# A change to a kernel

A Trainium2 kernel in Tile. Each change is traced through the code before it is run; then its result is given, and at the end why.

## The reference

~~~python
import jax, jax.numpy as jnp
from jax import lax
import numpy as np
D_MODEL = 2048
BATCH = 1
SEQ = 256
DEPTH = 1
CHUNK = 64
Q_BLOCK = 128
D_CONV = D_MODEL // 2
CONV_GROUPS = 8
CONV_K = 3
QK_NOPE = 128
QK_ROPE = 64
V_HEAD = 128
MLA_HEADS = (D_MODEL // 2) // V_HEAD
D_ATTN_OUT = MLA_HEADS * V_HEAD
Q_LORA = D_MODEL // 4
KV_LORA = D_MODEL // 4
ROPE_THETA = 10000.0
D_MIX = D_CONV + D_ATTN_OUT
IN_SPLIT_SIZES = (D_CONV, D_CONV, D_CONV, Q_LORA, KV_LORA, QK_ROPE)
IN_COLS = sum(IN_SPLIT_SIZES)
PEER_HEADS = 8
PEER_N_KEYS = 128
PEER_N_EXPERTS = PEER_N_KEYS * PEER_N_KEYS
PEER_QDIM = 256
PEER_TOPK = 16
PEER_TOKEN_BLOCK = 128
N_MOD = 6
EPS = 1e-6
NEG_INF = -1e30
kernel_name = 'hybrid_conv_mla_peer_adaln_block'
def rms_norm(x, g):
    x32 = x.astype(jnp.float32)
    y = x32 * lax.rsqrt(jnp.mean(x32 * x32, axis=-1, keepdims=True) + EPS)
    return (y * g.astype(jnp.float32)).astype(x.dtype)
def group_rms_norm(x, g, n_groups):
    shp = x.shape
    xg = x.reshape(shp[:-1] + (n_groups, shp[-1] // n_groups)).astype(jnp.float32)
    y = xg * lax.rsqrt(jnp.mean(xg * xg, axis=-1, keepdims=True) + EPS)
    return (y.reshape(shp) * g.astype(jnp.float32)).astype(x.dtype)
def rope_tables(seq, dim):
    inv = 1.0 / (ROPE_THETA ** (jnp.arange(0, dim, 2, dtype=jnp.float32) / dim))
    ang = jnp.arange(seq, dtype=jnp.float32)[:, None] * inv[None, :]
    return jnp.cos(ang), jnp.sin(ang)
def apply_rope(x, cos, sin):
    x32 = x.astype(jnp.float32)
    x1, x2 = jnp.split(x32, 2, axis=-1)
    out = jnp.concatenate([x1 * cos - x2 * sin, x2 * cos + x1 * sin], axis=-1)
    return out.astype(x.dtype)
def short_conv_mixer(b_gate, c_gate, h, conv_w):
    z = c_gate * h
    seq = z.shape[1]
    zp = jnp.pad(z, ((0, 0), (CONV_K - 1, 0), (0, 0)))
    y = conv_w[0] * zp[:, 0:seq]
    for k in range(1, CONV_K):
        y = y + conv_w[k] * zp[:, k:k + seq]
    return b_gate * y
def mla_attention(q_lat, kv_lat, k_rope_raw, g_q_lat, w_uq, g_kv_lat, w_ukv):
    bsz, seq, _ = q_lat.shape
    q = (rms_norm(q_lat, g_q_lat) @ w_uq).reshape(bsz, seq, MLA_HEADS, QK_NOPE + QK_ROPE)
    q_nope, q_rope = q[..., :QK_NOPE], q[..., QK_NOPE:]
    kv = (rms_norm(kv_lat, g_kv_lat) @ w_ukv).reshape(bsz, seq, MLA_HEADS, QK_NOPE + V_HEAD)
    k_nope, v = kv[..., :QK_NOPE], kv[..., QK_NOPE:]
    cos, sin = rope_tables(seq, QK_ROPE)
    q_rope = apply_rope(q_rope, cos[None, :, None, :], sin[None, :, None, :])
    k_rope = apply_rope(k_rope_raw, cos[None], sin[None])
    scale = (QK_NOPE + QK_ROPE) ** -0.5
    chunk_id = jnp.arange(seq) // CHUNK
    outs = []
    for blk in range(seq // Q_BLOCK):
        q0, q1 = blk * Q_BLOCK, (blk + 1) * Q_BLOCK
        s = (jnp.einsum('bqhd,bkhd->bhqk', q_nope[:, q0:q1], k_nope[:, :q1])
             + jnp.einsum('bqhr,bkr->bhqk', q_rope[:, q0:q1], k_rope[:, :q1])).astype(jnp.float32) * scale
        mask = chunk_id[None, :q1] <= chunk_id[q0:q1, None]
        s = jnp.where(mask, s, NEG_INF)
        p = jax.nn.softmax(s, axis=-1).astype(v.dtype)
        outs.append(jnp.einsum('bhqk,bkhd->bqhd', p, v[:, :q1]))
    o = jnp.concatenate(outs, axis=1)
    return o.reshape(bsz, seq, D_ATTN_OUT)
def peer_ffn(h, w_q, sub_keys, u_tab, v_tab):
    bsz, seq, d = h.shape
    q = (h @ w_q).reshape(bsz, seq, PEER_HEADS, 2, PEER_QDIM // 2)
    scores = jnp.einsum('bshpd,hpnd->bshpn', q, sub_keys).astype(jnp.float32)
    top_v, top_i = lax.top_k(scores, PEER_TOPK)
    cand = top_v[..., 0, :, None] + top_v[..., 1, None, :]
    cand = cand.reshape(bsz, seq, PEER_HEADS, PEER_TOPK * PEER_TOPK)
    best_v, best_i = lax.top_k(cand, PEER_TOPK)
    i1 = jnp.take_along_axis(top_i[..., 0, :], best_i // PEER_TOPK, axis=-1)
    i2 = jnp.take_along_axis(top_i[..., 1, :], best_i % PEER_TOPK, axis=-1)
    expert = i1 * PEER_N_KEYS + i2
    gate = jax.nn.softmax(best_v, axis=-1).astype(h.dtype)
    n_sel = PEER_HEADS * PEER_TOPK
    n_blk = (bsz * seq) // PEER_TOKEN_BLOCK
    hb = h.reshape(n_blk, PEER_TOKEN_BLOCK, d)
    eb = expert.reshape(n_blk, PEER_TOKEN_BLOCK, n_sel)
    gb = gate.reshape(n_blk, PEER_TOKEN_BLOCK, n_sel)
    def token_block(args):
        hx, ids, g = args
        u = u_tab[ids]
        a = jnp.einsum('td,tnd->tn', hx, u)
        act = jax.nn.gelu(a, approximate=False) * g
        return jnp.einsum('tn,tnd->td', act, v_tab[ids])
    out = lax.map(token_block, (hb, eb, gb))
    return out.reshape(bsz, seq, d)
def setup_inputs(seed: int = 0) -> dict:
    key = jax.random.key(seed)
    ks = jax.random.split(key, 20)
    f32 = jnp.float32
    nrm = lambda k, shape, s: jax.random.normal(k, shape, f32) * s
    gain = lambda k, shape: 1.0 + 0.02 * jax.random.normal(k, shape, f32)
    L = DEPTH
    return {
        'x': jax.random.normal(ks[0], (BATCH, SEQ, D_MODEL), f32),
        'c': jax.random.normal(ks[1], (BATCH, D_MODEL), f32),
        'w_ada': nrm(ks[2], (L, D_MODEL, N_MOD * D_MODEL), 0.5 * D_MODEL ** -0.5),
        'b_ada': nrm(ks[3], (L, N_MOD * D_MODEL), 0.02),
        'g_norm_mix': gain(ks[4], (L, D_MODEL)),
        'w_in': nrm(ks[5], (L, D_MODEL, IN_COLS), D_MODEL ** -0.5),
        'conv_w': nrm(ks[6], (L, CONV_K, D_CONV), CONV_K ** -0.5),
        'g_q_lat': gain(ks[7], (L, Q_LORA)),
        'w_uq': nrm(ks[8], (L, Q_LORA, MLA_HEADS * (QK_NOPE + QK_ROPE)), Q_LORA ** -0.5),
        'g_kv_lat': gain(ks[9], (L, KV_LORA)),
        'w_ukv': nrm(ks[10], (L, KV_LORA, MLA_HEADS * (QK_NOPE + V_HEAD)), KV_LORA ** -0.5),
        'g_out_conv': gain(ks[11], (L, D_CONV)),
        'g_out_attn': gain(ks[12], (L, D_ATTN_OUT)),
        'w_out': nrm(ks[13], (L, D_MIX, D_MODEL), D_MIX ** -0.5),
        'g_norm_ffn': gain(ks[14], (L, D_MODEL)),
        'peer_w_q': nrm(ks[15], (L, D_MODEL, PEER_HEADS * PEER_QDIM), D_MODEL ** -0.5),
        'peer_sub_keys': nrm(ks[16], (L, PEER_HEADS, 2, PEER_N_KEYS, PEER_QDIM // 2), (PEER_QDIM // 2) ** -0.5),
        'peer_u': nrm(ks[17], (L, PEER_N_EXPERTS, D_MODEL), D_MODEL ** -0.5),
        'peer_v': nrm(ks[18], (L, PEER_N_EXPERTS, D_MODEL), PEER_HEADS ** -0.5),
        'g_final': gain(ks[19], (D_MODEL,)),
    }
def reference(x, c, w_ada, b_ada, g_norm_mix, w_in, conv_w, g_q_lat, w_uq, g_kv_lat, w_ukv,
              g_out_conv, g_out_attn, w_out, g_norm_ffn, peer_w_q, peer_sub_keys, peer_u, peer_v, g_final):
    split_at = np.cumsum(IN_SPLIT_SIZES)[:-1].tolist()
    c_act = jax.nn.silu(c)
    for l in range(DEPTH):
        mod = c_act @ w_ada[l] + b_ada[l]
        sh_m, sc_m, gt_m, sh_f, sc_f, gt_f = [m[:, None, :] for m in jnp.split(mod, N_MOD, axis=-1)]
        h = rms_norm(x, g_norm_mix[l]) * (1 + sc_m) + sh_m
        proj = h @ w_in[l]
        b_g, c_g, h_c, q_lat, kv_lat, k_rope_raw = jnp.split(proj, split_at, axis=-1)
        conv_out = short_conv_mixer(b_g, c_g, h_c, conv_w[l])
        attn_out = mla_attention(q_lat, kv_lat, k_rope_raw, g_q_lat[l], w_uq[l],
                                 g_kv_lat[l], w_ukv[l])
        merged = jnp.concatenate([group_rms_norm(conv_out, g_out_conv[l], CONV_GROUPS),
                                  group_rms_norm(attn_out, g_out_attn[l], MLA_HEADS)], axis=-1)
        x = x + gt_m * (merged @ w_out[l])
        h2 = rms_norm(x, g_norm_ffn[l]) * (1 + sc_f) + sh_f
        x = x + gt_f * peer_ffn(h2, peer_w_q[l], peer_sub_keys[l], peer_u[l], peer_v[l])
    return rms_norm(x, g_final)
_drawn_inputs = setup_inputs
def setup_inputs(seed=0):
    import zlib
    import numpy as np
    out = dict(_drawn_inputs(seed))
    spreads = {}
    factors = {'g_norm_mix': 6.227,
     'g_q_lat': 8.0,
     'g_kv_lat': 8.0,
     'g_out_conv': 53.746,
     'g_out_attn': 21.419,
     'g_norm_ffn': 24.758,
     'g_final': 24.733}
    for name, (base, spread) in spreads.items():
        noise = np.random.default_rng([zlib.crc32(name.encode()), seed]).standard_normal(out[name].shape)
        drawn = base * np.exp(spread * noise) if base else spread * noise
        out[name] = __import__('jax').numpy.asarray(drawn.astype(out[name].dtype))
    for name, factor in factors.items():
        out[name] = (out[name] * factor).astype(out[name].dtype)
    return out
~~~

## The kernel

This version passes the check below. Parts that the changes do not touch are left out, as marked.

~~~python
from contextlib import ExitStack
import numpy as np
import concourse.bass as bass
import concourse.tile as tile
from concourse import mybir
from concourse._compat import with_exitstack
F32 = mybir.dt.float32
F32R = mybir.dt.float32r
BF = mybir.dt.bfloat16
U32 = mybir.dt.uint32
I32 = mybir.dt.int32
AF = mybir.ActivationFunctionType
ALU = mybir.AluOpType
AX = mybir.AxisListType
PSUM = bass.MemoryType.PSUM
DRAM = bass.MemoryType.DRAM
D = 2048
T = 256
NC_ = D // 128
EPS = 1e-6
NEG = -1e30
HEADS = 8
PHEADS = 8
TOPK = 16
NBLK = 128
UPART = 64
WRAW = 3
ARBUFS = 0
S2BUFS = 7
SIDE = 3.3
HPP = 60
HPU = 100
HPV = 0
T0_TO = 80
T1_FROM = 28
T1_TO = 109
SORT_FROM = 82
SORT_SIDE = 2.2
TAIL = 2
AHEAD = 6
LATE = 4
ADA_STEPS = (3, 3, 2)
ADA_LAST = (0, 1, 1)
PACE = (48 - sum(ADA_LAST)) / 43.0
ADA_PE = (2, 3, 6, 7, 10, 13)
ABLK = 8
TB = 16
VEC = {}
# ... lines 49 to 53 left out
NVEC = _off
class Halves:
    def __init__(self, parts):
        self.parts = parts
    def __getitem__(self, key):
        return self.parts[key[1] // 8][:, key[1] % 8]
def AGENDA(attend, conv_norm):
    return {
        3: [lambda: attend(0, 0)],
        5: [lambda: attend(1, 0)],
        7: [lambda: attend(1, 2)],
        9: [lambda: attend(0, 4)],
        11: [lambda: attend(1, 4)],
        13: [lambda: attend(1, 6)],
        15: [lambda: conv_norm(0, 4, "cn0")],
        17: [lambda: conv_norm(4, 2, "cn1")],
    }
# ... lines 71 to 93 left out
):
    nc = tc.nc
    V, S, PE = nc.vector, nc.scalar, nc.tensor
    cst = ctx.enter_context(tc.tile_pool(name="cst", bufs=1))
    wp = ctx.enter_context(tc.tile_pool(name="wp", bufs=2))
    psp = ctx.enter_context(tc.tile_pool(name="psp", bufs=8, space=PSUM))
    drp = ctx.enter_context(tc.tile_pool(name="drp", bufs=1, space=DRAM))
    gd = drp.tile([T // TB, 128, 128, TB], F32, name="gd")
    xd = drp.tile([2, 128, 2048], F32, name="xd")
    actd = drp.tile([NBLK * 128, T], F32, name="actd")
    def ps_tile(name):
        return psp.tile([128, 512], F32, tag="ps", name=name)
    ident = cst.tile([128, 128], F32, name="ident")
    ones = cst.tile([128, 128], F32, name="ones")
    V.memset(ones, 1.0)
    iota = cst.tile([128, 128], F32, name="iota")
    nc.gpsimd.iota(iota, pattern=[[1, 128]], base=0, channel_multiplier=0,
                   allow_small_or_imprecise_dtypes=True)
    pidx = cst.tile([128, 1], F32, name="pidx")
    nc.gpsimd.iota(pidx, pattern=[[0, 1]], base=0, channel_multiplier=1,
                   allow_small_or_imprecise_dtypes=True)
    modc = cst.tile([128, 5, 16], F32, name="modc")
    cact = cst.tile([128, 16], F32, name="cact")
    def load_raw(src, name):
        raw = wp.tile([128, 2048], F32, tag="wraw", name=name, bufs=WRAW)
        nc.sync.dma_start(raw, src)
        return raw
    def load_split(src, name, hp=HPP, alloc=None):
        raw = load_raw(src, "r" + name)
        with tc.high_priority(offset=hp):
            if alloc is not None:
                hi, lo = alloc("h" + name), alloc("l" + name)
            else:
                hi = wp.tile([128, 2048], F32R, tag="whi", name="h" + name)
                lo = wp.tile([128, 2048], F32R, tag="wlo", name="l" + name)
            S.activation(hi, raw, AF.Copy)
            V.tensor_tensor(lo, raw, hi.bitcast(F32), ALU.subtract)
        return hi, lo
    def split_to(src, hi, lo):
        S.activation(hi, src, AF.Copy)
        V.tensor_tensor(lo, src, hi.bitcast(F32), ALU.subtract)
    def mm3(dst, w, rhs, ncx, woff=0, sets=None):
        whi, wlo = w
        rhi, rlo = rhs
        sets = sets or (tuple(range(ncx)),)
        for cs in sets:
            for c in cs:
                sl = slice((woff + c) * 128, (woff + c + 1) * 128)
                PE.matmul(dst, lhsT=whi[:, sl], rhs=rhi[:, c], start=(c == sets[0][0]), stop=False)
                PE.matmul(dst, lhsT=whi[:, sl], rhs=rlo[:, c], start=False, stop=False)
            for c in cs:
                sl = slice((woff + c) * 128, (woff + c + 1) * 128)
                PE.matmul(dst, lhsT=wlo[:, sl], rhs=rhi[:, c], start=False, stop=(c == sets[-1][-1]))
    def rstd_of(pool, tag, ss, n, shape, name, bufs):
        def mk(k):
            return pool.tile(shape, F32, tag=tag, name=f"{name}{k}", bufs=bufs)
        v = mk("v")
        V.tensor_scalar(v, ss, 1.0 / n, EPS, ALU.mult, ALU.add)
        r = mk("r")
        S.activation(r, v, AF.Sqrt)
        V.reciprocal(r, r)
        V.scalar_tensor_tensor(v, v, -0.5, r, ALU.mult, ALU.mult)
        V.tensor_tensor(v, v, r, ALU.mult)
        V.scalar_tensor_tensor(r, v, 1.5, r, ALU.add, ALU.mult)
        return r
    def ada_acc(acc, m, k, pool=None):
        if pool is None:
            raw = load_raw(w_ada[m - 2, k], f"ada{m}_{k}")
        else:
            raw = pool.tile([128, 2048], F32, tag="ar", name=f"ada{m}_{k}", bufs=ARBUFS)
            nc.sync.dma_start(raw, w_ada[m - 2, k])
        if k == 0:
            V.tensor_scalar(acc, raw, cact[:, 0:1], None, ALU.mult)
        else:
            V.scalar_tensor_tensor(acc, raw, cact[:, k:k + 1], acc, ALU.mult, ALU.add)
    with tc.tile_pool(name="pre", bufs=1) as pre:
        def s2(name):
            return pre.tile([128, 512], F32, tag="s2", name=name, bufs=S2BUFS)
        def t8(name, dt=F32, shape=(128, 8, 256)):
            return pre.tile(list(shape), dt, tag="t8", name=name, bufs=6)
        vec = pre.tile([128, NVEC], F32, name="vec")
        nc.sync.dma_start(vec, vecs)
        nc.sync.dma_start(ident, c_mats[:, 0])
        perm = pre.tile([128, 128], F32, name="perm")
        zsel = pre.tile([128, 31], F32, name="zsel")
        V.memset(zsel, 0.0)
        V.memset(zsel[:, 15:16], 1.0)
        def vcol(name, i):
            o = VEC[name] + i
            return vec[:, o:o + 1]
        xt = pre.tile([128, 16, 256], F32, name="xt")
        for i in range(2):
            nc.sync.dma_start(xt[:, 8 * i:8 * i + 8], xT[:, 8 * i:8 * i + 8])
        rope_t = pre.tile([128, 2, 256], F32, name="rope_t")
        mask_t = pre.tile([128, 2, 512], F32, name="mask_t")
# ... lines 189 to 194 left out
        def spawn(gen):
            pending.append(gen)
            step(gen)
        def step(gen):
            if next(gen, StopIteration) is StopIteration:
                pending.remove(gen)
        def tick():
            for gen in list(pending):
                step(gen)
        def drain():
            while pending:
                tick()
        def ada_finish(m, acc):
            p = ps_tile(f"adaps{m}")
            for j in range(16):
                PE.matmul(p[:16, :128], lhsT=zsel[:, 15 - j:31 - j], rhs=acc[:, j * 128:(j + 1) * 128],
                          start=(j == 0), stop=(j == 15))
            row = s2(f"adarow{m}")
            V.tensor_copy(row[:16, :128], p[:16, :128])
            yield
            PE.transpose(p[:, 256:272], row[:16, :128], ident[:16, :16])
            ada_cols(m, 0, p[:, 256:272])
        def ada_cols(m, c0, src):
            n = src.shape[-1]
            b = VEC["b_ada"] + 16 * m + c0
            dst = modc[:, m, c0:c0 + n]
            V.tensor_tensor(dst, src, vec[:, b:b + n], ALU.add)
            if m in (1, 4):
                g = VEC["g_norm_mix" if m == 1 else "g_norm_ffn"] + c0
                V.scalar_tensor_tensor(dst, dst, 1.0, vec[:, g:g + n], ALU.add, ALU.mult)
        def ada_stream(ms):
            for m in ms:
                acc = t8(f"acc{m}", shape=(128, 2048))
                for k in range(16):
                    ada_acc(acc, m, k, pre if ARBUFS else None)
                    if k == 15:
                        spawn(ada_finish(m, acc))
                    yield
        def small(name, n):
            return pre.tile([128, n], F32, tag="sm", name=name, bufs=6)
        def ss_cols(dst, sq, i):
            for tt in range(2):
                PE.matmul(dst[:, 2 * i + tt:2 * i + tt + 1], lhsT=sq[:, tt * 128:(tt + 1) * 128],
                          rhs=ones[:, 0:1], start=True, stop=True)
        def rstd_cols(ps, k, n, nm):
            v = small(nm + "v", 8)[:, :k]
            V.tensor_scalar(v, ps[:, :k], 1.0 / n, EPS, ALU.mult, ALU.add)
            r = small(nm + "r", 8)[:, :k]
            S.activation(r, v, AF.Sqrt)
            V.reciprocal(r, r)
            V.scalar_tensor_tensor(v, v, -0.5, r, ALU.mult, ALU.mult)
            V.tensor_tensor(v, v, r, ALU.mult)
            V.scalar_tensor_tensor(r, v, 1.5, r, ALU.add, ALU.mult)
            return r
        def rstd_bc(r, cols, nm):
            pb = ps_tile(nm)
            for i, c in enumerate(cols):
                PE.matmul(pb[:, i * 128:(i + 1) * 128], lhsT=r[:, c:c + 1].to_broadcast([128, 128]),
                          rhs=ident, start=True, stop=True)
            return pb
        def big(tag, name, dt=F32R, shape=(128, 16, 256)):
            return cst.tile(list(shape), dt, tag=tag, name=name)
        def shift_split(src, shift, hi, lo):
            S.activation(hi, src, AF.Identity, bias=shift)
            V.scalar_tensor_tensor(lo, src, shift, hi.bitcast(F32), ALU.add, ALU.subtract)
# ... lines 260 to 270 left out
        r0 = pre.tile([128, 256], F32, name="r0")
# ... lines 272 to 274 left out
        def feed(x):
            tick()
            pace[0] += x
            while pace[0] >= 1.0:
                pace[0] -= 1.0
                next(ada, None)
# ... lines 281 to 284 left out
        def ada_q(q):
            for m in (1, 0):
# ... lines 287 to 314 left out
                yield
        def proj(src, nt, rhs, nm, sets=None):
            w = load_split(src[nt], f"{nm}{nt}")
            p = ps_tile(f"p{nm}{nt}")
            mm3(p[:, :256], w, rhs, 16, sets=sets)
            feed(PACE)
            return p[:, :256]
# ... lines 322 to 324 left out
        krT = pre.tile([128, 256], F32, name="krT")
        kr2 = pre.tile([128, 2, 256], F32, name="kr2")
        V.memset(kr2, 0.0)
        qrT = pre.tile([128, 4, 256], F32, name="qrT")
# ... lines 329 to 351 left out
        def rope(dst, raw, nm, after=None):
            yield
            sw = ps_tile(nm + "sw")
            PE.matmul(sw[:, :256], lhsT=perm, rhs=raw, start=True, stop=True)
            t2 = s2(nm + "t2")
            V.tensor_tensor(t2[:, :256], sw[:, :256], rope_t[:, 1], ALU.mult)
            V.tensor_tensor(dst, raw, rope_t[:, 0], ALU.mult)
            V.tensor_tensor(dst, dst, t2[:, :256], ALU.add)
            if after is not None:
                after()
        def kr_place():
            for i in range(2):
                V.tensor_copy(kr2[64 * i:64 * i + 64, i], krT[64 * i:64 * i + 64])
        mgs = {}
        def mg_conv():
            if 0 not in mgs:
                mgs[0] = (t8("mg0hi", F32R), t8("mg0lo", F32R))
            return mgs[0]
# ... lines 370 to 393 left out
        def wtile(nt):
            for gen in agenda.pop(tiles_done[0], ()):
                spawn(gen())
            tiles_done[0] += 1
            return proj(w_in, nt, h, "win")
# ... lines 399 to 427 left out
        def uk_tile(j):
            w = load_split(w_ukv[j], f"wuk{j}")
            for n2 in range(2):
                p = ps_tile(f"puk{j}_{n2}")
                pv = p.rearrange("p (n t) -> p n t", n=2)
                for i in range(2):
                    mm3(pv[:, i], w, (lathi[:, 4:8], latlo[:, 4:8]), 4, woff=(2 * n2 + i) * 4)
                i0 = 4 * j + 2 * n2
                S.activation(knT[:, i0:i0 + 2], pv, AF.Copy)
            feed(PACE)
# ... lines 438 to 451 left out
        ATT_SCALE = float(192 ** -0.5)
        def attend(qt, h0):
            nk = qt + 1
            kv = 128 * nk
            G = 4 // nk
# ... lines 457 to 467 left out
            st = pre.tile([128, 3, 4], F32, tag="st", name=nm + "st", bufs=3)
# ... lines 469 to 514 left out
        def pin_nt(i):
            return pin[i // 2][:, (i % 2) * 256:(i % 2) * 256 + 256]
        def after_in0(g):
            tick()
            if g < 2:
                for c in range(2):
                    i = 4 * g + 2 * c
                    S.activation(lat[:, i:i + 2], pin[i // 2].rearrange("p (c t) -> p c t", c=2), AF.Copy)
                spawn(lat_chain(g, ("g_q_lat", "g_kv_lat")[g]))
            else:
                kraw = s2("kraw")
                S.activation(kraw[:, :256], pin_nt(8), AF.Copy)
                spawn(rope(krT, kraw[:, :256], "kr", kr_place))
        for _ in ada_q(0):
# ... lines 529 to 568 left out
        vt = pre.tile([128, 2, 1024], F32, tag="t8", name="vt", bufs=6)
# ... lines 570 to 584 left out
        def wout_evict(dt, p):
            V.scalar_tensor_tensor(xt[:, dt], p, modc[:, 2, dt:dt + 1], xt[:, dt], ALU.mult, ALU.add)
            sq = s2(f"x1sq{dt}")
            S.activation(sq[:, :256], xt[:, dt], AF.Square)
            if dt == 0:
                V.tensor_copy(sacc1[:, :256], sq[:, :256])
            else:
                V.tensor_tensor(sacc1[:, :256], sacc1[:, :256], sq[:, :256], ALU.add)
        def wout_scale(dt):
            S.activation(xs1[:, dt], xt[:, dt], AF.Copy, scale=modc[:, 4, dt:dt + 1])
# ... lines 595 to 621 left out
        for _ in ada:
# ... lines 623 to 633 left out
        for tt in range(2):
            x1 = t8(f"x1_{tt}", shape=(128, 2048))
            for d4 in range(4):
                p = ps_tile(f"x1p{tt}_{d4}")
                for j in range(4):
                    PE.transpose(p[:, j * 128:(j + 1) * 128],
                                 xt[:, 4 * d4 + j, tt * 128:(tt + 1) * 128], ident)
                S.activation(x1[:, d4 * 512:(d4 + 1) * 512], p, AF.Copy)
            S.dma_start(xd[tt], x1)
    ap_ = ctx.enter_context(tc.tile_pool(name="ap", bufs=1))
    gp = ctx.enter_context(tc.tile_pool(name="gp", bufs=2))
    sp = ctx.enter_context(tc.tile_pool(name="sp", bufs=1))
    def a8(name, shape=(128, 8, 256), dt=F32):
        return ap_.tile(list(shape), dt, tag="A", name=name, bufs=UPART // ABLK)
    def g8(name, shape, dt=F32):
        return gp.tile(list(shape), dt, tag="G", name=name)
    keyT = a8("keyT", (128, 16, 128))
    S.dma_start(keyT, keys)
    qT = [a8(f"qT{i}") for i in range(2)]
    sc = [a8(f"sc{i}", (128, 16, 128)) for i in range(2)]
    tks = a8("tks", (128, 2048))
    svs = [tks[:, i * 256:(i + 1) * 256].rearrange("p (h k) -> p h k", k=16) for i in range(2)]
    sis = [tks[:, 512 + i * 256:768 + i * 256].bitcast(U32).rearrange("p (h k) -> p h k", k=16)
           for i in range(2)]
    sifs = [tks[:, 1024 + i * 256:1280 + i * 256].rearrange("p (h k) -> p h k", k=16) for i in range(2)]
    def m1(name, dt=F32):
        return sp.tile([128, 256], dt, tag="m1", name=name, bufs=5)
    def e2(name):
        return sp.tile([128, 512], F32, tag="e2", name=name, bufs=4)
    def top16(dv, di, s_, tmp):
        V.max(dv[:, 0:8], s_)
        V.max_index(di[:, 0:8], dv[:, 0:8], s_)
        V.match_replace(tmp, dv[:, 0:8], s_, -3.0e38)
        V.max(dv[:, 8:16], tmp)
        V.max_index(di[:, 8:16], dv[:, 8:16], tmp)
    def key_scores(q4):
        for tt in range(2):
            ps = ps_tile(f"psc{q4}_{tt}")
            for j in range(4):
                hp = 4 * q4 + j
                PE.matmul(ps[:, j * 128:(j + 1) * 128],
                          lhsT=qT[hp // 8][:, hp % 8, tt * 128:(tt + 1) * 128], rhs=keyT[:, hp],
                          start=True, stop=True)
            S.activation(sc[tt][:, 4 * q4:4 * q4 + 4].rearrange("p a b -> p (a b)"), ps, AF.Copy)
    def key_topk(q4):
        for tt in range(2):
            for hp in range(4 * q4, 4 * q4 + 4):
                top16(svs[tt][:, hp], sis[tt][:, hp], sc[tt][:, hp], e2(f"tmp{tt}_{hp}")[:, :128])
    for nt in range(16):
        w = load_split(w_q[nt], f"wq{nt}")
        p = ps_tile(f"pq{nt}")
        mm3(p[:, :256], w, h2, 16)
        S.activation(qT[nt // 8][:, nt % 8], p[:, :256], AF.Copy)
        if nt % 4 == 0 and nt:
            key_scores(nt // 4 - 1)
        if nt % 4 == 1 and nt > 1:
            key_topk(nt // 4 - 1)
    i1T, i2T, gT = [m1(n) for n in ("i1T", "i2T", "gT")]
    work = cst.tile([128, 4096], F32, tag="T2", name="work")
    gmax = [work[:, 2048 + 128 * i:2176 + 128 * i] for i in range(2)]
    stages = {}
    def oh_make(tt, q):
        ohs = []
        for j in range(2):
            oh = e2(f"oh{tt}_{q}_{j}").rearrange("p (j a i) -> p j a i", j=2, a=2)
            for jj in range(2):
                t = tt * 128 + q * 4 + 2 * j + jj
                V.tensor_scalar(oh[:, jj, 0], iota, i2T[:, t:t + 1], None, ALU.is_equal)
                V.tensor_scalar(oh[:, jj, 1], iota, i1T[:, t:t + 1], gT[:, t:t + 1],
                                ALU.is_equal, ALU.mult)
            ohs.append(oh)
        return ohs
    def oh_use(tt, q, ohs):
        tb, qq = divmod(q, TB // 4)
        if qq == 0:
            stages[tt, tb] = g8(f"stage{tt}_{tb}", (128, 128, TB))
        stage = stages[tt, tb]
        p = ps_tile(f"gps{tt}_{q}")
        for j in range(4):
            oh = ohs[j // 2]
            PE.matmul(p[:, j * 128:(j + 1) * 128], lhsT=oh[:, j % 2, 0], rhs=oh[:, j % 2, 1],
                      start=True, stop=True)
        S.activation(stage[:, :, qq * 4:(qq + 1) * 4].rearrange("p i t -> p t i"),
                     p.rearrange("p (t i) -> p t i", t=4), AF.Copy)
        if qq == TB // 4 - 1:
            S.dma_start(gd[tt * (128 // TB) + tb], stage)
            if tb == 0:
                V.tensor_reduce(gmax[tt], stage, AX.X, ALU.max)
            else:
                mx = e2(f"mx{tt}_{tb}")[:, :128]
                V.tensor_reduce(mx, stage, AX.X, ALU.max)
                V.tensor_tensor(gmax[tt], gmax[tt], mx, ALU.max)
    def side_steps():
        key_scores(3)
        yield 0.5
        key_topk(3)
        yield 8.0
        held = None
        for tt in range(2):
            V.tensor_copy(sifs[tt], sis[tt])
            tk = sp.tile([128, 2048], F32, tag="tk", name=f"tk{tt}")
            cand = g8(f"cand{tt}", (128, 8, 16, 16))
            svv = svs[tt].rearrange("p (h two) k -> p h two k", two=2)
            sfv = sifs[tt].rearrange("p (h two) k -> p h two k", two=2)
            V.tensor_tensor(cand, svv[:, :, 0].unsqueeze(3).to_broadcast([128, 8, 16, 16]),
                            svv[:, :, 1].unsqueeze(2).to_broadcast([128, 8, 16, 16]), ALU.add)
            yield 2.7
            bv = tk[:, 768:896].rearrange("p (h k) -> p h k", k=16)
# ... lines 742 to 772 left out
            for i in range(3):
                PE.transpose(pt[:, i * 128:(i + 1) * 128], sel[:, i].rearrange("p h k -> p (h k)"), ident)
            ts_ = slice(tt * 128, (tt + 1) * 128)
            V.tensor_copy(i1T[:, ts_], pt[:, 0:128])
            V.tensor_copy(i2T[:, ts_], pt[:, 128:256])
            V.tensor_copy(gT[:, ts_], pt[:, 256:384])
            yield 1.0
            for q in range(32):
                ohs = oh_make(tt, q)
                if held is not None:
                    oh_use(*held)
                held = (tt, q, ohs)
                yield 1.8
        oh_use(*held)
        yield 0.1
    def gtf_steps(acc):
        for k in range(16):
            ada_acc(acc, 5, k)
            yield
    def gtf_finish(acc):
        bt = g8("bt", (128, 2048))
        nc.gpsimd.dma_start(bt, b_gtf.partition_broadcast(128))
        for j in range(4):
            p = ps_tile(f"gtfp{j}")
            sl = slice(j * 512, (j + 1) * 512)
            PE.matmul(p, lhsT=ones, rhs=acc[:, sl], start=True, stop=True)
            V.tensor_tensor(acc[:, sl], p, bt[:, sl], ALU.add)
    perm = cst.tile([128, 128], U32, name="perm_idx")
    miss = cst.tile([128, 1], I32, name="miss")
    def sort_steps():
# ... lines 803 to 805 left out
        for tt in range(2):
# ... lines 807 to 823 left out
        PE.matmul(pr, lhsT=tri, rhs=cls.rearrange("p c i -> p (c i)"), start=True, stop=False,
                  skip_group_check=True)
# ... lines 826 to 839 left out
        plo = work[:, 1024:1280].rearrange("p (c i) -> p c i", c=2)
        V.tensor_copy(plo[:, 0], ri)
        V.tensor_copy(plo[:, 1], rj)
        lim = work[:, 1416:1420]
        V.tensor_scalar(lim[:, 0:1], tot[:, 4:5], -1.0, 128.0 * T1_FROM, ALU.mult, ALU.add)
        V.tensor_tensor(lim[:, 1:2], tot[:, 4:5], tot[:, 5:6], ALU.add)
        V.tensor_tensor(lim[:, 2:3], lim[:, 1:2], tot[:, 6:7], ALU.add)
        V.tensor_single_scalar(lim[:, 1:2], lim[:, 1:2], -128.0 * T0_TO, ALU.add)
        V.tensor_single_scalar(lim[:, 2:3], lim[:, 2:3], -128.0 * T1_TO, ALU.add)
        V.tensor_reduce(lim[:, 3:4], lim[:, 0:3], AX.X, ALU.max)
        V.tensor_single_scalar(lim[:, 3:4], lim[:, 3:4], 0.0, ALU.is_gt)
        V.tensor_copy(miss, lim[:, 3:4])
        yield 5.0
        pi = ps_tile("inv")
        for ch in range(8):
            isl = slice(ch * 16, (ch + 1) * 16)
            oh = a8(f"sl{ch}", (128, 2, 16, 128), BF)
            vals = a8(f"sv{ch}", (128, 16, 2, 128), BF)
            it = iota.unsqueeze(1).to_broadcast([128, 16, 128])
            for i in range(2):
                V.tensor_tensor(oh[:, i], it, plo[:, i, isl].unsqueeze(2).to_broadcast([128, 16, 128]),
                                ALU.is_equal)
                yield 2.4
            V.tensor_scalar(vals[:, :, 0], oh[:, 1], pidx, None, ALU.mult)
            V.tensor_tensor(vals[:, :, 1], oh[:, 1], iota[:, isl].unsqueeze(2).to_broadcast([128, 16, 128]),
                            ALU.mult)
            yield 4.4
            for i in range(16):
                PE.matmul(pi[:, :256], lhsT=oh[:, 0, i], rhs=vals[:, i].rearrange("p a b -> p (a b)"),
                          start=(ch == 0 and i == 0), stop=(ch == 7 and i == 15))
        pf = work[:, 1280:1408]
        V.tensor_copy(pf, pi[:, 0:128])
        V.scalar_tensor_tensor(pf, pi[:, 128:256], 128.0, pf, ALU.mult, ALU.add)
        V.tensor_copy(perm, pf)
        yield 1.0
    side = side_steps()
    budget = 0.0
    def pay(x):
        nonlocal budget
        budget += x
        while budget > 0:
            st = next(side, None)
            if st is None:
                break
            budget -= st
    ab = []
    def weigh(k, n=ABLK):
        gg = g8(f"gg{k}", (128, T // TB, ABLK, TB))
        nc.gpsimd.tensor_copy(gg[0:1, 0, 0, 0:1], ab[(i1 - 1) // ABLK][0:1, (i1 - 1) % ABLK, 0:1])
        nc.gpsimd.dma_start(gg, gd[:, :, k * ABLK:(k + 1) * ABLK, :].rearrange("tb p i t -> p tb i t"))
        av = ab[k].rearrange("p i (a t) -> p i a t", t=TB)
        gv = gg.rearrange("p a i t -> p i a t")
        (V if n < ABLK else nc.gpsimd).tensor_tensor(av[:, :n], av[:, :n], gv[:, :n], ALU.mult)
        put(k, n)
        return av, gv
    def put(k, n):
        nc.gpsimd.dma_start(actd[k * ABLK * 128:(k * ABLK + n) * 128].rearrange("(i p) t -> p i t", p=128), ab[k][:, :n])
    zero = e2("zero")
    V.memset(zero, 0.0)
    S.dma_start(actd[(NBLK - TAIL) * 128:].rearrange("(i p) t -> p i t", p=128),
                zero.rearrange("p (i t) -> p i t", i=TAIL))
    for i1 in range(NBLK):
        if i1 % ABLK == 0:
            ab.append(a8(f"A{i1}"))
        w = load_split(peer_u[i1], f"u{i1}", HPU)
        p = ps_tile(f"pu{i1}")
        mm3(p[:, :256], w, h2, 16)
        S.activation(ab[-1][:, i1 % ABLK], p[:, :256], AF.Gelu)
        if i1 < UPART:
            pay(SIDE)
            continue
        if i1 == UPART:
            for _ in side:
                pass
            gtf = sp.tile([128, 2048], F32, tag="tk", name="gtf")
            gts = gtf_steps(gtf)
            side = sort_steps()
            budget = 0.0
        if i1 % 4 == 0 and (i1 - UPART) // 4 < NBLK // ABLK - 1:
            weigh((i1 - UPART) // 4)
        if i1 == NBLK - TAIL - 1:
            last = weigh(i1 // ABLK, ABLK - TAIL)
        if i1 >= NBLK - TAIL:
            r = i1 % ABLK
            V.tensor_tensor(last[0][:, r], last[0][:, r], last[1][:, r], ALU.mult)
        if i1 >= SORT_FROM:
            pay(SORT_SIDE)
        if i1 % 3 == 2:
            next(gts, None)
        if i1 == NBLK - 10:
            for _ in gts:
                pass
            gtf_finish(gtf)
    for _ in side:
# ... lines 934 to 936 left out
    def index(b):
        return bass.IndirectOffsetOnAxis(ap=perm[:, b:b + 1], axis=0)
    def v_raw(b, name):
        raw = a8(f"rv{name}", (128, 2048))
        if b >= 0:
            nc.gpsimd.indirect_dma_start(raw, None, v_rows, index(b))
        else:
            nc.sync.dma_start(raw, peer_v[NBLK + b])
        return raw
    turn = [0]
    def hi_lo(name):
        k = turn[0]
        turn[0] += 1
        if k % 4 < 2:
            return [wp.tile([128, 2048], F32R, tag="w" + x, name=f"{x[0]}v{name}") for x in ("hi", "lo")]
        return spare[:, k % 2], cst.tile([128, 2048], F32R, tag="T3" + "ab"[k % 2], name=f"lv{name}")
    def v_block(raw, w, av, mm, tts, start=(), stop=()):
        hi, lo = w
        with tc.high_priority(offset=HPV):
            S.activation(hi, raw, AF.Copy)
            V.tensor_tensor(lo, raw, hi.bitcast(F32), ALU.subtract)
        mh, ml = mm
        cs = slice(tts[0] * 128, (tts[-1] + 1) * 128)
        split_to(av[:, cs], mh[:, cs], ml[:, cs])
        for tt in tts:
            tsl = slice(tt * 128, (tt + 1) * 128)
            terms = list(enumerate(((mh, hi), (mh, lo), (ml, hi))))
            order = [(t, d4) for t in terms for d4 in range(4)]
            if tt in stop:
                order = [(t, d4) for d4 in range(4) for t in terms]
            for (i, (lhs, rhs)), d4 in order:
                PE.matmul(po[tt * 4 + d4], lhsT=lhs[:, tsl], rhs=rhs[:, d4 * 512:(d4 + 1) * 512],
                          start=(tt in start and i == 0), stop=(tt in stop and i == 2))
    units = []
    rest = []
    for b in range(NBLK):
        tts = [b < T0_TO, T1_FROM <= b < T1_TO]
        units.append((b, [tt for tt in range(2) if tts[tt]]))
        rest.append((b, [tt for tt in range(2) if not tts[tt]]))
    both = [u for u in units if len(u[1]) == 2]
    ones_ = [u for u in units if len(u[1]) == 1]
    rest = [u for u in rest if u[1]]
    main = []
    late = ones_[-LATE:]
    ones_ = ones_[:-LATE]
    while both or ones_:
        if ones_:
            main.append(ones_.pop(0))
        if both:
            main.append(both.pop(0))
    main += late
    tails = [v_raw(i - TAIL, f"d{i}") for i in range(TAIL)]
    raws, ms = [], []
    def fetch_raw(n):
        if n < len(main):
            raws.append(v_raw(main[n][0], f"{main[n][0]}"))
    def fetch_m(n):
        if n < len(main):
            if n % 8 == 0:
                ms.append(g8(f"mc{n}", (128, 8, 256)))
            nc.gpsimd.indirect_dma_start(ms[-1][:, n % 8], None, actd[:, :], index(main[n][0]))
    for n in range(AHEAD - TAIL):
# ... lines 999 to 1001 left out
    spare = None
    for i in range(TAIL):
        v_block(tails[i], hi_lo(f"d{i}"), ab[-1][:, ABLK - TAIL + i],
                [m1(f"m{x}d{i}", F32R) for x in "hl"], (0, 1), start=(0, 1) if i == 0 else ())
    final = {}
    for n, (b, tts) in enumerate(main):
        for tt in tts:
            final[tt] = n
    spare = cst.tile([128, 2, 2048], F32R, tag="T1", name="hvs")
    gfin = oacc = None
    for n, (b, tts) in enumerate(main):
        for k in ((AHEAD - TAIL + n * 2, AHEAD - TAIL + n * 2 + 1) if n < TAIL else (n + AHEAD,)):
            fetch_raw(k)
            fetch_m(k)
        if n % 4 == 0:
            mm = wp.tile([128, 4, 2, 256], F32R, tag="wraw", name=f"mm{n}", bufs=WRAW)
        v_block(raws[n], hi_lo(f"{b}"), ms[n // 8][:, n % 8], (mm[:, n % 4, 0], mm[:, n % 4, 1]), tts,
                stop=[tt for tt in tts if final[tt] == n])
        if n == len(main) - 1 - AHEAD:
            flag = nc.values_load(miss[0:1, 0:1], min_val=0, max_val=1)
            xr = a8("xr", (128, 2048))
            with tc.If(flag > 0):
                xw = cst.tile([128, 2, 2048], F32R, tag="T2", name="xw")
                xm = e2("xm")
                xs = [sp.tile([128, 512], F32R, tag="e2", name=f"xs{i}", bufs=4) for i in range(2)]
                for rb, rtts in rest:
                    nc.gpsimd.indirect_dma_start(xr, None, v_rows, index(rb))
                    nc.gpsimd.indirect_dma_start(xm[:, :256], None, actd[:, :], index(rb))
                    v_block(xr, (xw[:, 0], xw[:, 1]), xm[:, :256], xs, rtts)
            oacc = cst.tile([128, 2, 2048], F32, tag="T2", name="oacc")
            for tt in range(2):
                nc.sync.dma_start(oacc[:, tt], xd[tt])
            gfin = a8("gfin", (128, 2048))
            nc.sync.dma_start(gfin, g_final.partition_broadcast(128))
    def add_up(po, j, tt, name):
        ds_ = slice(j * 512, (j + 1) * 512)
        tmp = e2(name)
        V.tensor_tensor(tmp, po[tt * 4 + j], gtf[:, ds_], ALU.mult)
        nc.gpsimd.tensor_tensor(oacc[:, tt, ds_], oacc[:, tt, ds_], tmp, ALU.add)
    for tt in range(2):
        fs = sp.tile([128, 4], F32, tag="fs", name=f"fs{tt}", bufs=2)
        for d4 in range(4):
            add_up(po, d4, tt, f"ev{tt}_{d4}")
            S.activation(po[tt * 4 + d4], oacc[:, tt, d4 * 512:(d4 + 1) * 512], AF.Square, accum_out=fs[:, d4:d4 + 1])
        fsum = sp.tile([128, 1], F32, tag="fsum", name=f"fsum{tt}", bufs=2)
        V.tensor_reduce(fsum, fs, AX.X, ALU.add)
        r = rstd_of(sp, "frs", fsum, D, [128, 1], f"fr{tt}", 4)
        for d4 in range(4):
            ds_ = slice(d4 * 512, (d4 + 1) * 512)
            V.tensor_tensor(oacc[:, tt, ds_], oacc[:, tt, ds_], gfin[:, ds_], ALU.mult)
        for hf in range(2):
# ... lines 1053 to 1058 left out
def _col(a):
    a = np.asarray(a).reshape(-1, 128)
    return np.ascontiguousarray(a.T)
def _lhs_tiles(w):
    k, n = w.shape
    return np.ascontiguousarray(w.reshape(k // 128, 128, n // 128, 128).transpose(2, 1, 0, 3)).reshape(
        n // 128, 128, k)
def _consts():
# ... lines 1067 to 1071 left out
    rope[:, 0] = np.tile(cos, (4, 1))
# ... lines 1073 to 1077 left out
    mask[:, 0] = np.tile(m0, (1, 4))
    mask[:, 1] = np.tile(m1, (1, 2))
# ... lines 1080 to 1086 left out
def kernel(**inputs):
# ... lines 1088 to 1127 left out
    for name, arr in named:
        arr = np.ascontiguousarray(arr)
        arrays[f"in_{name}_dram"] = arr
        args.append(nc.dram_tensor(f"in_{name}_dram", arr.shape, _mybir.dt.from_np(arr.dtype),
                                   kind="ExternalInput").ap())
    args.append(nc.dram_tensor("out_0_dram", (T, D), _mybir.dt.from_np(np.dtype("float32")),
# ... lines 1134 to 1139 left out
~~~

## The check

Each version is built for the chip and then run in the instruction-level simulator with its race detector on. The run must end, and the outputs must be finite and agree with the reference within bounds. A version can fail by a data race, a semaphore race, a deadlock, NaN or inf, wrong values, a read of memory that it has not written, or a refusal by the build. The simulator fills memory that was never written with NaN and refuses most reads of bytes that still belong to an earlier tile. Tile gives a tile its slot at its first write; tiles of one tag take their slots in the order in which the code first writes them, while other ready work may be reordered; a deadlock over slots is found when the kernel is built.

## Change 1, to the kernel above

~~~diff
--- before.py
+++ after.py
@@ -23,7 +23,10 @@
 PHEADS = 8
 TOPK = 16
 NBLK = 128
-UPART = 64
+UPART = 48
+ABUFS = 8
+E2BUFS = 4
+HOLD = 2
 WRAW = 3
 ARBUFS = 0
 S2BUFS = 7
@@ -34,8 +37,8 @@
 T0_TO = 80
 T1_FROM = 28
 T1_TO = 109
-SORT_FROM = 82
-SORT_SIDE = 2.2
+SORT_FROM = 60
+SORT_SIDE = 2.0
 TAIL = 2
 AHEAD = 6
 LATE = 4
@@ -644,7 +647,7 @@
     gp = ctx.enter_context(tc.tile_pool(name="gp", bufs=2))
     sp = ctx.enter_context(tc.tile_pool(name="sp", bufs=1))
     def a8(name, shape=(128, 8, 256), dt=F32):
-        return ap_.tile(list(shape), dt, tag="A", name=name, bufs=UPART // ABLK)
+        return ap_.tile(list(shape), dt, tag="A", name=name, bufs=ABUFS)
     def g8(name, shape, dt=F32):
         return gp.tile(list(shape), dt, tag="G", name=name)
     keyT = a8("keyT", (128, 16, 128))
@@ -659,7 +662,7 @@
     def m1(name, dt=F32):
         return sp.tile([128, 256], dt, tag="m1", name=name, bufs=5)
     def e2(name):
-        return sp.tile([128, 512], F32, tag="e2", name=name, bufs=4)
+        return sp.tile([128, 512], F32, tag="e2", name=name, bufs=E2BUFS)
     def top16(dv, di, s_, tmp):
         V.max(dv[:, 0:8], s_)
         V.max_index(di[:, 0:8], dv[:, 0:8], s_)
@@ -693,15 +696,16 @@
     gmax = [work[:, 2048 + 128 * i:2176 + 128 * i] for i in range(2)]
     stages = {}
     def oh_make(tt, q):
+        t = tt * 128 + q * 4
+        it = iota.unsqueeze(1).to_broadcast([128, 4, 128])
         ohs = []
-        for j in range(2):
-            oh = e2(f"oh{tt}_{q}_{j}").rearrange("p (j a i) -> p j a i", j=2, a=2)
-            for jj in range(2):
-                t = tt * 128 + q * 4 + 2 * j + jj
-                V.tensor_scalar(oh[:, jj, 0], iota, i2T[:, t:t + 1], None, ALU.is_equal)
-                V.tensor_scalar(oh[:, jj, 1], iota, i1T[:, t:t + 1], gT[:, t:t + 1],
-                                ALU.is_equal, ALU.mult)
+        for i, src in enumerate((i2T, i1T)):
+            oh = e2(f"oh{tt}_{q}") if i else work[:, 2304 + 512 * (q % 3):2816 + 512 * (q % 3)]
+            oh = oh.rearrange("p (t i) -> p t i", t=4)
+            V.tensor_tensor(oh, it, src[:, t:t + 4].unsqueeze(2).to_broadcast([128, 4, 128]), ALU.is_equal)
             ohs.append(oh)
+        for j in range(4):
+            S.activation(ohs[1][:, j], ohs[1][:, j], AF.Copy, scale=gT[:, t + j:t + j + 1])
         return ohs
     def oh_use(tt, q, ohs):
         tb, qq = divmod(q, TB // 4)
@@ -710,8 +714,7 @@
         stage = stages[tt, tb]
         p = ps_tile(f"gps{tt}_{q}")
         for j in range(4):
-            oh = ohs[j // 2]
-            PE.matmul(p[:, j * 128:(j + 1) * 128], lhsT=oh[:, j % 2, 0], rhs=oh[:, j % 2, 1],
+            PE.matmul(p[:, j * 128:(j + 1) * 128], lhsT=ohs[0][:, j], rhs=ohs[1][:, j],
                       start=True, stop=True)
         S.activation(stage[:, :, qq * 4:(qq + 1) * 4].rearrange("p i t -> p t i"),
                      p.rearrange("p (t i) -> p t i", t=4), AF.Copy)
@@ -728,7 +731,7 @@
         yield 0.5
         key_topk(3)
         yield 8.0
-        held = None
+        held = []
         for tt in range(2):
             V.tensor_copy(sifs[tt], sis[tt])
             tk = sp.tile([128, 2048], F32, tag="tk", name=f"tk{tt}")
@@ -779,11 +782,12 @@
             yield 1.0
             for q in range(32):
                 ohs = oh_make(tt, q)
-                if held is not None:
-                    oh_use(*held)
-                held = (tt, q, ohs)
-                yield 1.8
-        oh_use(*held)
+                held.append((tt, q, ohs))
+                if len(held) > HOLD:
+                    oh_use(*held.pop(0))
+                yield 1.2
+        for h_ in held:
+            oh_use(*h_)
         yield 0.1
     def gtf_steps(acc):
         for k in range(16):
@@ -851,22 +855,27 @@
         V.tensor_copy(miss, lim[:, 3:4])
         yield 5.0
         pi = ps_tile("inv")
-        for ch in range(8):
-            isl = slice(ch * 16, (ch + 1) * 16)
-            oh = a8(f"sl{ch}", (128, 2, 16, 128), BF)
-            vals = a8(f"sv{ch}", (128, 16, 2, 128), BF)
-            it = iota.unsqueeze(1).to_broadcast([128, 16, 128])
+        it = iota.unsqueeze(1).to_broadcast([128, 4, 128])
+        late = None
+        def invert(ch, oh, vals):
+            for i in range(4):
+                PE.matmul(pi[:, :256], lhsT=oh[:, 0, i], rhs=vals[:, i].rearrange("p a b -> p (a b)"),
+                          start=(ch == 0 and i == 0), stop=(ch == 31 and i == 3))
+        for ch in range(32):
+            isl = slice(ch * 4, (ch + 1) * 4)
+            oh = sp.tile([128, 2, 4, 128], BF, tag="e2", name=f"sl{ch}", bufs=E2BUFS)
+            vals = sp.tile([128, 4, 2, 128], BF, tag="e2", name=f"sv{ch}", bufs=E2BUFS)
             for i in range(2):
-                V.tensor_tensor(oh[:, i], it, plo[:, i, isl].unsqueeze(2).to_broadcast([128, 16, 128]),
+                V.tensor_tensor(oh[:, i], it, plo[:, i, isl].unsqueeze(2).to_broadcast([128, 4, 128]),
                                 ALU.is_equal)
-                yield 2.4
             V.tensor_scalar(vals[:, :, 0], oh[:, 1], pidx, None, ALU.mult)
-            V.tensor_tensor(vals[:, :, 1], oh[:, 1], iota[:, isl].unsqueeze(2).to_broadcast([128, 16, 128]),
+            V.tensor_tensor(vals[:, :, 1], oh[:, 1], iota[:, isl].unsqueeze(2).to_broadcast([128, 4, 128]),
                             ALU.mult)
-            yield 4.4
-            for i in range(16):
-                PE.matmul(pi[:, :256], lhsT=oh[:, 0, i], rhs=vals[:, i].rearrange("p a b -> p (a b)"),
-                          start=(ch == 0 and i == 0), stop=(ch == 7 and i == 15))
+            if late is not None:
+                invert(*late)
+            late = (ch, oh, vals)
+            yield 2.4
+        invert(*late)
         pf = work[:, 1280:1408]
         V.tensor_copy(pf, pi[:, 0:128])
         V.scalar_tensor_tensor(pf, pi[:, 128:256], 128.0, pf, ALU.mult, ALU.add)
@@ -883,13 +892,20 @@
                 break
             budget -= st
     ab = []
-    def weigh(k, n=ABLK):
-        gg = g8(f"gg{k}", (128, T // TB, ABLK, TB))
-        nc.gpsimd.tensor_copy(gg[0:1, 0, 0, 0:1], ab[(i1 - 1) // ABLK][0:1, (i1 - 1) % ABLK, 0:1])
-        nc.gpsimd.dma_start(gg, gd[:, :, k * ABLK:(k + 1) * ABLK, :].rearrange("tb p i t -> p tb i t"))
+    ggs = {}
+    def gate(gg, p, i1):
+        nc.gpsimd.tensor_copy(gg[p:p + 1, 0, 0, 0:1], ab[i1 // ABLK][p:p + 1, i1 % ABLK, 0:1])
+    def ask(k, i1):
+        gg = ggs[k] = g8(f"gg{k}", (128, T // TB, ABLK, TB))
+        gate(gg, 32, i1)
+        nc.gpsimd.dma_start(gg[32:], gd[:, 32:, k * ABLK:(k + 1) * ABLK, :].rearrange("tb p i t -> p tb i t"))
+    def weigh(k, i1, n=ABLK):
+        gg = ggs.pop(k)
+        gate(gg, 0, i1)
+        nc.gpsimd.dma_start(gg[:32], gd[:, :32, k * ABLK:(k + 1) * ABLK, :].rearrange("tb p i t -> p tb i t"))
         av = ab[k].rearrange("p i (a t) -> p i a t", t=TB)
         gv = gg.rearrange("p a i t -> p i a t")
-        (V if n < ABLK else nc.gpsimd).tensor_tensor(av[:, :n], av[:, :n], gv[:, :n], ALU.mult)
+        V.tensor_tensor(av[:, :n], av[:, :n], gv[:, :n], ALU.mult)
         put(k, n)
         return av, gv
     def put(k, n):
@@ -898,6 +914,13 @@
     V.memset(zero, 0.0)
     S.dma_start(actd[(NBLK - TAIL) * 128:].rearrange("(i p) t -> p i t", p=128),
                 zero.rearrange("p (i t) -> p i t", i=TAIL))
+    NG = NBLK // ABLK
+    asks, weighs = {}, {}
+    for k in range(NG):
+        at = max(UPART + k * (NBLK - TAIL - 3 - UPART) // (NG - 1) - 3, UPART, min(8 * k + 8, NBLK - TAIL - 6))
+        asks.setdefault(at, []).append(k)
+        if k < NG - 1:
+            weighs.setdefault(at + 3, []).append(k)
     for i1 in range(NBLK):
         if i1 % ABLK == 0:
             ab.append(a8(f"A{i1}"))
@@ -915,16 +938,18 @@
             gts = gtf_steps(gtf)
             side = sort_steps()
             budget = 0.0
-        if i1 % 4 == 0 and (i1 - UPART) // 4 < NBLK // ABLK - 1:
-            weigh((i1 - UPART) // 4)
+        for k in weighs.get(i1, ()):
+            weigh(k, i1 - 1)
+        for k in asks.get(i1, ()):
+            ask(k, i1 - 1)
         if i1 == NBLK - TAIL - 1:
-            last = weigh(i1 // ABLK, ABLK - TAIL)
+            last = weigh(NG - 1, i1, ABLK - TAIL)
         if i1 >= NBLK - TAIL:
             r = i1 % ABLK
             V.tensor_tensor(last[0][:, r], last[0][:, r], last[1][:, r], ALU.mult)
         if i1 >= SORT_FROM:
             pay(SORT_SIDE)
-        if i1 % 3 == 2:
+        if i1 % 4 == 2:
             next(gts, None)
         if i1 == NBLK - 10:
             for _ in gts:
@@ -1023,7 +1048,7 @@
             with tc.If(flag > 0):
                 xw = cst.tile([128, 2, 2048], F32R, tag="T2", name="xw")
                 xm = e2("xm")
-                xs = [sp.tile([128, 512], F32R, tag="e2", name=f"xs{i}", bufs=4) for i in range(2)]
+                xs = [sp.tile([128, 512], F32R, tag="e2", name=f"xs{i}", bufs=E2BUFS) for i in range(2)]
                 for rb, rtts in rest:
                     nc.gpsimd.indirect_dma_start(xr, None, v_rows, index(rb))
                     nc.gpsimd.indirect_dma_start(xm[:, :256], None, actd[:, :], index(rb))
~~~

### Trace

1. The hunks, in order.
   - Constants: `UPART = 48`, `ABUFS = 8`, `E2BUFS = 4`, `HOLD = 2`, `SORT_FROM = 60`, `SORT_SIDE = 2.0`.
   - `a8`, `e2` and `xs` take their `bufs` from the new names: 8, 4 and 4.
   - `oh_make`: one broadcast `is_equal` per index over four tokens. The `i2T` one-hot goes to `work[:, 2304 + 512 * (q % 3):...]`, the `i1T` one-hot to an `e2` tile, then scaled by `gT` on ScalarE.
   - `oh_use`: matmul operands become `ohs[0][:, j]` and `ohs[1][:, j]`.
   - `side_steps`: `held` becomes a list of depth `HOLD`.
   - `sort_steps`: 32 chunks of 4 columns in `e2` slots, with matmuls one chunk late.
   - `weigh` is split into `ask` (partitions 32 up) and `weigh` (partitions 0 to 31), each behind a `gate` copy. The multiply moves to VectorE.
   - A computed schedule `asks`/`weighs`; `gts` steps on `i1 % 4 == 2`.

2. Tag A: do eight slots suffice with `UPART = 48`? `keyT`, `qT` (2), `sc` (2) and `tks` take six; `A0` and `A8` take the other two. `A16` follows `qT[0]`, whose last reader is `key_scores(1)`, before the side steps. `A24` and `A32` follow `keyT` and `qT[1]`, whose last reader is `key_scores(3)`, the first side step, and `A40` and `A48` follow `sc`, released by `key_topk(3)`, the second side step. `A56` follows `tks`, after `for _ in side` at 48. The old count was also 64 // 8 = 8, so space does not change here.

3. Schedule by hand. (128 - 2 - 3 - 48) = 75 and 75 // 15 = 5, so `at = max(45 + 5k, 48, min(8k + 8, 120))`. This gives k=0: 48, k=1: 50, k=2: 55, k=7: 80, k=12: 105, k=13: 112, k=14: 120, k=15: 120. The weighs come 3 later: 51, 53, 58, ..., 115, 123; block 15 goes at 125. Block 13 (rows 104 to 111) is complete by 115, block 14 (112 to 119) by 123, and rows 120 to 125 by 125. `A64` needs `A0`, put at 51; `A120` needs `A56`, put at 83. Each put precedes the reuse.

4. Tag G: two slots. At 48 and 50 `gg0` and `gg1` are asked; `gg2` at 55 follows the weighs at 51 and 53. At the end `gg12` is weighed at 108, `gg13` asked at 112 and weighed at 115, `bt` made at 118, `gg14` and `gg15` asked at 120. `gg15` needs `bt` free, and the last reader of `bt` is in `gtf_finish` at 118. Nothing closes a cycle.

5. Is all of `gg` written before the VectorE multiply? `gg[32:]` is filled by `ask`, `gg[:32]` by `weigh`. The gate elements at partitions 32 and 0 are then overwritten by those DMAs, and Tile orders that overlap. Its operands are SBUF on GpSimd, which the Trainium skill permits; only PSUM is barred. The `gd` reads come after the side generator is drained at 48, so every `S.dma_start(gd[...], stage)` is already issued, and the tracked DRAM tile carries the dependency.

6. `sort_steps` `e2` use: `[128, 2, 4, 128]` in bf16 is 2048 bytes, the same as 512 fp32. `late` holds two tiles and the new chunk takes two, four in all; `invert(*late)` comes before the next chunk's allocation. Start falls on ch 0, i 0 and stop on ch 31, i 3, covering columns 0 to 127. The opening lines of `sort_steps` are left out and nothing is inferred from them.

7. `oh_make` operands: `it` and the broadcast are `[128, 4, 128]`, and each half holds 512 columns. `gT[:, t + j:t + j + 1]` is a per-partition scale for ScalarE, as the engine allows. `work` columns run from 2304 to 3840 at most, inside 4096 and above `gmax` (2048 to 2303). The roles also match: lhsT is the `i2T` one-hot, rhs is the `i1T` one-hot times the gate.

8. `e2` depth: at q the list holds two older tiles plus the new one, three live; `mx` is the fourth. At the change of `tt`, two `e2` tiles are held, and the old code also held two there. The `e2` side closes.

9. The `work` side is a hand-rolled ring of three indexed by `q % 3`. Is a slot ever rewritten before its pending use? First trips, tt 0: q=0 slot 0, q=1 slot 1, q=2 slot 2, and then `oh_use` of q=0. At q=3, slot 0 is rewritten after q=0 was used. Middle, q=16: slot 1, last held by q=13, which was used during trip 15. Within one `tt` the ring is sound.

10. Last trips of tt 0: q=30 is in slot 0 and q=31 in slot 1. After q=31 the list is [(0,29), (0,30), (0,31)] and `held.pop(0)` uses 29, leaving (0,30) and (0,31). `held` is created before the `tt` loop and is not emptied between halves: `for h_ in held` stands after both.

11. First trip of tt 1: q=0, and `0 % 3` is 0. `ohs = oh_make(tt, q)` runs first and writes work columns 2304 to 2815, exactly where the `i2T` one-hots of (0,30) stand. Only afterwards does `oh_use(*held.pop(0))` read `ohs[0]` for (0,30). The second trip does the same: q=1 writes slot 1, which holds (0,31), before its use. 32 trips per half is not a multiple of three, so the ring slips at the boundary.

12. Does Tile save this? `work` is one tile, and its dependencies follow program order: the VectorE write comes earlier in the code, so the matmul is made to wait for it. No race arises; the matmul orderly reads the new contents. The rhs is in an `e2` tile and is still that of tokens 120 to 123, then 124 to 127. The lhsT holds the second expert index of tokens 128 to 135.

13. Consequence: for tokens 120 to 127 the gates land at (own i1, another token's i2), so `stage0_7` is written to `gd` with wrong expert pairs. All values stay finite, and `gmax` and the sort see ordinary numbers. The FFN term of eight whole output rows is summed over other experts, weighed by gelu of different activations. `g_norm_ffn` is scaled by 24.758, so those activations, and the error, are large. For tt 1 the final drain uses its two entries without any later write, so it is right.

14. Remaining: `gts` steps at 50, 54, ..., 118 give 18 chances for 16 pieces, and 118 also drains the rest. `ggs.pop(15)` at 125 follows its ask at 120. Neither fails.

15. Weighing: slots, schedule and operands close on the printed lines. The ring slip at the `tt` boundary occurs on every schedule because program order itself is wrong. The forecast is finite outputs with eight token rows, 120 to 127, well away from the reference.

Verdict before the run: it gives wrong values (chance of passing: 4 in 100).

### Result

The version gave wrong values.

~~~text
output 0 (1, 256, 2048): relative error 8.639e-02 (under 2e-2 is asked for); farthest at (0, 122, 1785): 142.70616149902344 for 1.9051425457000732
~~~

## Trying a fix

Step 11 found it: the farthest element, (0, 122, 1785), is row 122, one of tokens 120 to 123 whose `i2T` one-hots `oh_make` overwrites through `q % 3`. The error 8.639e-02 fits eight bad rows. The slot index must run on across `tt`.

~~~diff
--- before.py
+++ after.py
@@ -701,5 +701,5 @@
         ohs = []
         for i, src in enumerate((i2T, i1T)):
-            oh = e2(f"oh{tt}_{q}") if i else work[:, 2304 + 512 * (q % 3):2816 + 512 * (q % 3)]
+            oh = e2(f"oh{tt}_{q}") if i else work[:, 2304 + 512 * (t // 4 % 3):2816 + 512 * (t // 4 % 3)]
             oh = oh.rearrange("p (t i) -> p t i", t=4)
             V.tensor_tensor(oh, it, src[:, t:t + 4].unsqueeze(2).to_broadcast([128, 4, 128]), ALU.is_equal)
~~~

`t // 4` counts 0 to 63 over both halves, so trip 32 writes slot 2, whose holder (0, 29) was used in trip 31. Three slots then cover two held entries and the new one throughout. Columns still end at 3840, and no tile is added, so slots and deadlocks are as in the run that finished. The remaining risk is a smaller value error elsewhere, hidden behind the eight rows. Chance of passing: 93 in 100.

The patched version passed the check.

The run confirms that counting the ring over both halves removes the wrong values; the patched version was not run on a chip. The patch cures the fault: each held one-hot stays in place until its matmuls. It adds no order beyond what the ring needs and gives up no part of the change. `q % 3` stands at no other printed place. The one hunk was tested alone.

## Why change 1 failed

The deciding rule comes from the settled behaviour of Tile together with the code: a tracked buffer orders accesses as the code writes them, and it does not keep old contents for a reader that comes later in the code. A ring indexed by hand must therefore outlast every pending entry by its own arithmetic.

The first kernel kept both one-hots in `e2` tiles, whose slots Tile does not reuse before the last reader.

A chip would compute the same wrong gates (not run), since the emitted order itself is wrong.

The trace in hindsight. The forecast was right. Steps 10 and 11 decided it, and both hold. Step 12 correctly turned a suspected race into wrong values. Recounted: the schedule 48, 50, 55, 80, 105, 112, 120, 120; eighteen `gts` chances; `e2` tiles of 2048 bytes; ring columns 2304 to 3840. The result places the worst element inside the forecast rows and lists no other rows. The pass of the patched version shows that the ring slip was the whole of the failure in the check, but it does not show row by row how far the error reached. Step 6 left the hidden opening of `sort_steps` undecided, and the verdict did not need it.

To carry over. When a change replaces pool tiles with a hand-indexed ring and lets pending entries outlive an inner loop, check the slot index across the restart of that loop, not only within it.
